# A change to a kernel

A Trainium2 kernel in raw Bass. Each change is traced through the code before it is run; then its result is given, and at the end why.

## The inputs

From the reference program:

~~~python
D_MODEL = 1024
BATCH = 1
SEQ = 512
DEPTH = 1
GDN_HEADS = 8
GDN_DK = 128
GDN_DV = 128
GDN_CONV = 4
GDN_CHUNK = 64
DSA_HEADS = 8
DSA_KV_HEADS = 2
DSA_DH = 128
IDX_HEADS = 8
IDX_DIM = 64
TOPK_MAX = 256
Q_BLOCK = 128
D_FF = 2816
FFN_CONV = 3
EPS = 1e-6
GDN_QK_W = GDN_HEADS * GDN_DK
GDN_V_W = GDN_HEADS * GDN_DV
GDN_CONV_CH = 2 * GDN_QK_W + GDN_V_W
DSA_Q_W = DSA_HEADS * DSA_DH
DSA_KV_W = DSA_KV_HEADS * DSA_DH
IDX_Q_W = IDX_HEADS * IDX_DIM
IN_SPLITS = (GDN_CONV_CH, GDN_V_W, GDN_HEADS, GDN_HEADS,
             DSA_Q_W, DSA_KV_W, DSA_KV_W, IDX_Q_W, IDX_DIM, IDX_HEADS,
             D_MODEL, D_MODEL)
N_IN = GDN_CONV_CH + GDN_V_W + 2 * GDN_HEADS + DSA_Q_W + 2 * DSA_KV_W + IDX_Q_W + IDX_DIM + IDX_HEADS + 2 * D_MODEL
DEPTH_2 = 2
N_A = DEPTH_2 // 2
N_B = DEPTH_2 - N_A
RMS_EPS = 1e-6
FOX_HEADS = 16
FOX_HEAD_DIM = D_MODEL // FOX_HEADS
FOX_WIDTH = FOX_HEADS * FOX_HEAD_DIM
MLA_HEADS = 16
MLA_NOPE = 64
MLA_ROPE = 32
MLA_V = 64
def setup_inputs(seed=0):
    out = dict(first_inputs(seed))
    for name, value in second_inputs(seed + 1).items():
        if name != "x":
            out[name + "_2"] = value
    return out
def setup_inputs(seed=0):
    import zlib
    import numpy as np
    out = dict(_drawn_inputs(seed))
    spreads = {}
    factors = {'gdn_norm_g': 6.115,
     'idx_k_norm_g': 5.148,
     'branch_gate_b': 8.0,
     'norm2_g': 3.099,
     'ffn_conv_b': 2.92,
     'attn_norm_2': 4.992,
     'ffn_norm_2': 2.843,
     'kv_norm_2': 8.0,
     'ckv_norm_2': 8.0,
     'cq_norm_2': 8.0,
     'final_norm_2': 2.79}
    for name, (base, spread) in spreads.items():
        noise = np.random.default_rng([zlib.crc32(name.encode()), seed]).standard_normal(out[name].shape)
        drawn = base * np.exp(spread * noise) if base else spread * noise
        out[name] = __import__('jax').numpy.asarray(drawn.astype(out[name].dtype))
    for name, factor in factors.items():
        out[name] = (out[name] * factor).astype(out[name].dtype)
    return out
~~~

## The kernel

This version passes the check below. Parts that the changes do not touch are left out, as marked.

~~~python
from contextlib import ExitStack
import numpy as np
import concourse.bass as bass
from concourse import mybir
F32 = mybir.dt.float32
F32R = mybir.dt.float32r
BF16 = mybir.dt.bfloat16
I32 = mybir.dt.int32
ACT = mybir.ActivationFunctionType
ALU = mybir.AluOpType
AX = mybir.AxisListType.X
P = 128
# ... lines 13 to 19 left out
GH = 8
# ... lines 21 to 29 left out
SEGS = [("misc", 1, 8), ("gk", 8, 8), ("gq", 8, 8), ("gv", 8, 8), ("zga", 16, 8),
# ... lines 31 to 36 left out
BASE, KT, CNT = {}, {}, {}
_n = 0
for _name, _c, _k in SEGS:
    BASE[_name], CNT[_name], KT[_name] = _n, _c, _k
    _n += _c
PANELS = _n
KT_OF = [k for _, c, k in SEGS for _ in range(c)]
# ... lines 44 to 55 left out
NORMS = {"norm1": (8, "x", True), "ikn": (0, "h", True), "norm2": (8, "x", True), "final1": (0, "h", True),
# ... lines 57 to 65 left out
XR, YR, YH, SQ, NROW, NTMP, NHI = {}, {}, {}, {}, {}, {}, {}
# ... lines 67 to 86 left out
def build(nc, I, out):
    with ExitStack() as ctx:
        def sb(name, shape, dt=F32):
            return ctx.enter_context(nc.sbuf_tensor("b_" + name, shape, dt))
        def sem(name):
            return ctx.enter_context(nc.semaphore(name))
# ... lines 93 to 116 left out
        pb = [ctx.enter_context(nc.psum_tensor(f"bank{i}", [P, T], F32)) for i in range(8)]
# ... lines 118 to 126 left out
        def V(name, c=0, rows=slice(0, P)):
            if isinstance(c, int):
                return vec[rows, VO[name] + c:VO[name] + c + 1]
            return vec[rows, bass.ds(c + VO[name], 1)]
# ... lines 131 to 150 left out
        w_hi, w_lo, mm_done, out_free = sem("panel_hi"), sem("panel_lo"), sem("products_done"), sem("bank_read")
# ... lines 152 to 158 left out
        def wait(eng, s, v, base=0):
            if isinstance(v, int) and v <= 0:
                return
            eng.wait_ge(s, v + base if base else v)
# ... lines 163 to 170 left out
        def load(sp, seg, after=None):
            kt, base = KT[seg], BASE[seg]
            def step(n, t, q, r):
# ... lines 174 to 179 left out
        def split_hi(act, n, half, par, kt):
            act.wait_ge(w_raw[par], (half + 1) * 16)
            cols = slice(0, kt * P)
            if n in PARTED:
                act.wait_ge(p_mm, PARTED.index(n) + 1)
                act.activation(wh[:, par, 0:CUT * P], raw[:, par, 0:CUT * P], ACT.Copy).then_inc(p_hi, 1)
                cols = slice(CUT * P, kt * P)
            wait(act, mm_done, n - 1)
            act.activation(wh[:, par, cols], raw[:, par, cols], ACT.Copy).then_inc(w_hi, 1)
        def split_lo(dve, n, half, par, kt):
            dve.wait_ge(w_hi, n + 1)
            cols = slice(CUT * P if n in PARTED else 0, kt * P)
            dve.tensor_tensor(wl[:, par, cols], raw[:, par, cols], wh[:, par, cols].bitcast(F32),
                              ALU.subtract).then_inc(w_lo, 1)
# ... lines 194 to 207 left out
        def split_and(eng, split, seg, post, post_first=False):
            base = BASE[seg]
            def step(n, t, q, r):
                par = (base + r) % 2
                if split is split_lo and n + 2 in PARTED:
                    split_part_lo(eng, n + 2)
                if post is not None and post_first:
                    post(n, t, q, r, pb[par])
                if not isinstance(n, int):
                    split(eng, n + 2, q + ((base + r) // 2 + 1), par, KT[seg])
                elif n + 2 < PANELS:
                    split(eng, n + 2, (n + 2) // 2, par, KT_OF[n + 2])
                if post is not None and not post_first:
                    post(n, t, q, r, pb[par])
            each_panel(eng, seg, step)
        def products(pe, seg, hi, lo, tile0=0, ready=None, between=None, first=0):
            kt, base = KT[seg], BASE[seg]
            def step(n, t, q, r):
# ... lines 226 to 246 left out
        def split_first(eng, split, seg, post):
            def step(n, t, q, r):
# ... lines 249 to 252 left out
        def products_first(pe, seg, hi, lo, tile0=0, ready=None):
            def step(n, t, q, r):
# ... lines 255 to 259 left out
        def slice_k(pe, n, par, k, kt, hi, lo, tile0, free=None):
# ... lines 261 to 300 left out
        def norm_pool(pool, name):
# ... lines 302 to 305 left out
            if dst != "h":
                hi, lo, rdy = (xh, xl, x_ready) if dst == "x" else (yh, yl, y_ready)
# ... lines 308 to 333 left out
        def norm_act(act, name):
            cnt, dst, own = NORMS[name]
            hi = xh if dst == "x" else yh
# ... lines 337 to 340 left out
        def late_place(name):
            hi, lo, rdy, base = (xh, xl, x_ready, XR) if NORMS[name][1] == "x" else (yh, yl, y_ready, YR)
            return hi, lo, rdy, base[name], 2 if name == "cqn" else 0
        def late_hi(act, name, t, src, gain=None):
            hi, _, _, _, t0 = late_place(name)
            act.activation(tile_of(hi, t + t0 if t0 else t), src, ACT.Copy, scale=V(gain or name, t)).then_inc(n_hi, 1)
        def late_lo(dve, name, t, src, gain=None):
            hi, lo, rdy, base, t0 = late_place(name)
# ... lines 349 to 417 left out
        ra_, rb2 = row2[:, 0:NB], row2[:, NB:2 * NB]
# ... lines 419 to 430 left out
        def hidden_dve(dve, l, ch, norm=None):
            first, _ = PAIRS[ch]
            side = {0: 0, 1: FT}
            def post(n, t, q, r, bank):
# ... lines 435 to 442 left out
                scaled = raws[r] if l == "c" else dst
# ... lines 444 to 535 left out
        def conv_load(sp, seg):
            def step(n, t, q, r):
# ... lines 538 to 632 left out
        def conv_act(act):
            for m in range(ZGA + ALONE):
# ... lines 635 to 647 left out
                if 3 <= m < 27:
                    c, hd, bank = m - 3, (m - 3) % 8, pb[2 + (m - 3) % 2]
                    act.wait_ge(g_tr, c + 1)
                    if c < 16:
                        for b in range(NB):
                            at = GH * b + hd
                            last = act.activation(junk[c % 2][:, B(b)], bank[:, B(b)], ACT.Square,
                                                  accum_out=ss[:, c // 8, at:at + 1])
# ... lines 656 to 714 left out
        def conv_dve(dve):
            for m in range(ZGA + ALONE):
# ... lines 717 to 762 left out
                if m in (11, 19):
                    dve.wait_ge(g_rh, 1 + (m == 19))
                    at = 2 * (m == 19)
# ... lines 766 to 945 left out
        def gdn_dve(dve):
# ... lines 947 to 949 left out
            for i in range(GITER):
# ... lines 951 to 953 left out
                for lv, l in enumerate(LV):
                    for s in range(2):
# ... lines 956 to 958 left out
                        dve.tensor_tensor(odd, odd, packed(b[1][:, 0:256], l), ALU.subtract).then_inc(g_tu, 1)
                    if lv == 0 and three:
                        gate(PAIR0[i])
                for c in range(NB):
                    for s in range(2):
                        hd, b = 2 * i + s, gbanks(s)
                        if c > 0:
# ... lines 966 to 968 left out
                            dve.tensor_tensor(uu[s][:, B(c)], uu[s][:, B(c)], b[0][:, 0:P], ALU.add).then_inc(g_vn, 1)
                    for s in range(2):
# ... lines 971 to 976 left out
                        else:
                            dve.wait_ge(g_S, i * 6 + (2 * (c - 1) + s + 1))
                            dve.scalar_tensor_tensor(out=state[:, s, :], in0=state[:, s, :], scalar=dl[:, c, hd:hd + 1],
                                                     in1=b[1][:, 0:P], op0=ALU.mult, op1=ALU.add).then_inc(g_S, 1)
# ... lines 981 to 999 left out
        i_mean, i_key, i_sq, i_s, i_r, i_acc, i_cs, i_qh, i_z, i_kh, i_kl = (
            sem("idx_" + n) for n in "mean key_steps squares dots relu summed causal q_hi zeros k_hi k_lo".split())
        SCORES = [(i, 2 * j + s) for j in range(4) for s in range(2) for i in (3, 2, 1)]
        IDX = BASE["idx"]
        DKV, DQS, GB = BASE["dkv"], BASE["dqs"], BASE["gb"]
        vraw = [take((17 + g) * T, T) for g in range(2)]
        vD = operands("dsa_v", arena_at + 4 * 23 * T, 2, NB, 2 * P)
        pTd = operands("dsa_pT", arena_at + 4 * 27 * T, 2, 1280)
# ... lines 1008 to 1015 stand in the diff
        COL = {3: 0, 2: 1, 0: 2, 1: 3}
        GROUPS = [(3,), (2, 0), (1,)]
        TURNED = ((pb[5][:, :], 0, 512), (pb[6][:, :], 512, 512), (pb[4][:, 256:512], 1024, 256))
        def spot(i):
            return {3: pb[2][:, 0:512], 2: pb[3][:, 0:384], 0: pb[3][:, 384:512], 1: pb[4][:, 0:256]}[i]
        def projected(p):
            return DS[:, 16, :] if p == 0 else DS[:, 8 + p - 5, :] if p < 9 else DS[:, p - 9, :]
        def index_pe(pe):
            def dot(u):
                i, hh = SCORES[u]
                wait(pe, i_r, u - 2)
                s_, j, half, nk = pb[2 + u % 3][:, 0:(i + 1) * P], hh // 2, hh % 2, (i + 1) * P
                pe.matmul(s_, iqh[:, j, B(i)], ikh[:, half, 0:nk], start=True, stop=False)
                pe.matmul(s_, iqh[:, j, B(i)], ikl[:, half, 0:nk], start=False, stop=False)
                pe.matmul(s_, iql[:, j, B(i)], ikh[:, half, 0:nk], start=False, stop=True).then_inc(i_s, 1)
            for p in range(17):
# ... lines 1032 to 1051 left out
                if p == 11:
                    for g in range(2):
# ... lines 1054 to 1056 left out
                        m.then_inc(d_vt, 1)
        def index_act(act):
            for p in range(17):
# ... lines 1060 to 1063 left out
                if p == 3:
                    act.wait_ge(i_key, 2)
                    act.wait_ge(i_z, 2)
                    for half in range(2):
                        rows = slice(64 * half, 64 * half + 64)
                        act.activation(ikh[rows, half, :], ikn[rows, :], ACT.Copy).then_inc(i_kh, 1)
                if 4 <= p < 7:
                    for u in range(8 * (p - 4), 8 * (p - 4) + 8):
                        act.wait_ge(i_s, u + 1)
                        wait(act, i_acc, u - 2)
                        nk = (SCORES[u][0] + 1) * P
                        act.activation(rl[:, u % 3, 0:nk], pb[2 + u % 3][:, 0:nk], ACT.Relu).then_inc(i_r, 1)
# ... lines 1076 to 1111 left out
        def index_dve(dve):
            for p in range(7):
# ... lines 1114 to 1130 left out
                if p >= 4:
                    for u in range(8 * (p - 4), 8 * (p - 4) + 8):
                        i, hh = SCORES[u]
                        dve.wait_ge(i_r, u + 1)
                        nk, w = (i + 1) * P, mT[:, i, 2, hh:hh + 1]
# ... lines 1136 to 1165 left out
        DFILL, DDONE = {}, {}
# ... lines 1167 to 1177 left out
        def dsa_pe(pe):
            def panel_slices(some):
                for t, k in some:
                    n = GB + t
                    if t < 8:
                        slice_k(pe, n, n % 2, k, 8, xh, xl, 0)
                    else:
                        pe.wait_ge(y_ready, YR["gb"] + k + 1)
                        slice_k(pe, n, n % 2, k, 8, yh, yl, 0)
            def dots(h_):
                for j, group in enumerate(GROUPS):
                    wait(pe, d_m, 3 * h_ - 2 + j)
                    for i in group:
                        m = pe.matmul(spot(i), DS[:, h_, B(i)], DS[:, 8 + h_ // 4, 0:(i + 1) * P], start=True, stop=True)
                    m.then_inc(d_s, 1)
            def turn(h_, t):
                p = dsa_p[h_ % 2]
                if t == 0:
                    pe.wait_ge(d_n, h_ + 1)
                    wait(pe, d_tl, 3 * h_)
# ... lines 1198 to 1203 left out
                if t == 2:
                    if h_ + 1 < 8:
                        pe.wait_ge(d_m, 3 * h_ + 6)
                    for i in range(2, 4):
                        m = pe.transpose(pb[4][:, B(i)], p[:, POFF[i] + 2 * P:POFF[i] + 3 * P], ident)
                m.then_inc(d_pt, 1)
            def values(h_, j):
                c0, n = (0, 512, 1024, 896)[j], T - j * P
                if j == 0:
                    wait(pe, d_y, h_)
                    pe.wait_ge(d_vl, 2)
                pe.wait_ge(d_tl, 3 * h_ + (0, 1, 2, 1)[j] + 1)
# ... lines 1216 to 1219 left out
                if j == 2:
                    m.then_inc(d_o, 1)
            pe.wait_ge(out_free, DQS + 8)
            pe.wait_ge(i_r, len(SCORES))
            for h_ in range(-1, 8):
# ... lines 1225 to 1230 left out
                panel_slices(DFILL[h_][1])
                if h_ >= 0:
                    turn(h_, 2)
                panel_slices(DFILL[h_][2])
# ... lines 1235 to 1237 left out
                panel_slices(DFILL[h_][3])
                if h_ >= 0:
                    values(h_, 2)
            panel_slices(DTAIL)
        def gb_gate(act, t):
            act.wait_ge(mm_done, GB + t + 1)
            if t == 0:
                act.wait_ge(i_key, 3)
# ... lines 1246 to 1265 stand in the diff
                    act.dma_start(h[:, h_ - 1, :], I["x"][h_ - 1]).then_inc(s_xt[h_ - 1], 16)
                if h_ in DDONE:
                    t = DDONE[h_]
                    split_hi(act, GB + t + 2, (GB + t + 2) // 2, (GB + t) % 2, 8)
# ... lines 1270 to 1276 stand in the diff
                    dve.wait_ge(out_free, GB + t + 1)
# ... lines 1278 to 1284 stand in the diff
                            wait(dve, d_pt, 3 * h_)
                        for i in group:
                            nk = (i + 1) * P
# ... lines 1288 to 1319 stand in the diff
                    pool.tensor_tensor(yl[:, t, :], sgb[t], yh[:, t, :].bitcast(F32), ALU.subtract).then_inc(y_ready, 1)
        frow, frow2, frow3 = (take((24 + j) * T, T) for j in range(3))
        dec_hi, dec_lo = operands("fox_decay_hi", arena_at + 4 * 27 * T, T), operands("fox_decay_lo", arena_at + 4 * 28 * T, T)
        QA, KA = operands("fox_qa", arena_at + 4 * 24 * T, 3, T), operands("fox_ka", arena_at + 4 * 27 * T, 3, T)
        QB = operands("fox_qb", arena_at + 4 * 3 * T, 3, T)
# ... lines 1325 to 1362 stand in the diff
        cs, rt = take(20480, T), take(20992, T)
        ang, kf, ri32 = take(8192, T), take(8704, T), take(9216, T).bitcast(I32)
        posi = take(9728, T).bitcast(I32)
        h_s, h_m, h_e, h_n, h_t, h_th, h_tl, h_o, h_y = d_s, d_m, d_e, d_n, d_pt, d_th, d_tl, d_o, d_y
        h_hot, h_b, h_f = (sem("heads_" + n) for n in "one_hot lower_half y_lo".split())
        v_mm, v_hi, v_lo = sem("v_products"), sem("v_hi"), sem("v_lo")
        k_mm, k_ev, k_ea = sem("k_products"), sem("k_copied_dve"), sem("k_copied_act")
        c_n, c_hi, c_lo = sem("ckv_normed"), sem("ckv_hi"), sem("ckv_lo")
        hm, hs, hr = (take(21504 + 8 * j, 2, 4) for j in range(3))
        causal = mats[:, MO["zero0"]:MO["zero0"] + NB, :].rearrange("p a b -> p (a b)")
        class Heads:
            def __init__(self, name, first, scale, q, k, v, p, hi, lo, y, tmp, kt, operand, nxt):
                self.name, self.first, self.scale = name, first, scale
                self.q, self.k, self.v, self.p, self.hi, self.lo, self.y, self.tmp = q, k, v, p, hi, lo, y, tmp
                self.kt, self.operand, self.nxt = kt, operand, nxt
                thirds = [0, (kt + 2) // 3, kt - kt // 4 if kt == 8 else 4, kt]
                self.fill = {}
                for h_ in range(-1, 13):
# ... lines 1381 to 1387 stand in the diff
                if h_ >= 16:
                    return BASE[self.nxt] + h_ - 16
                return BASE["uqb"] + h_ - 1 if self.name == "mla" else BASE["fqk"] + h_
        HALF = [slice(0, 64), slice(64, 128)]
        vF_ = operands("fox_v", arena_at + 4 * 8 * T, NB, 16, P)
        pTf = operands("fox_pT", arena_at + 4 * 35 * T, 2, 1280)
        fox_p = [take(30 * T + 1280 * r, 1280) for r in range(2)]
        FOX = Heads("fox", 8, 0.125, None, None, vF_, fox_p,
# ... lines 1396 to 1402 left out
        MLA = Heads("mla", 24, 96.0 ** -0.5, qM3, lambda h_: kM[:, h_, :], vM_, mla_p,
                    [xh[:, 0, :], xh[:, 1, :], pT2[:, 0, :]], [xl[:, 0, :], xl[:, 1, :], pT2[:, 1, :]],
                    [ssq[:, :], rrow[:, :]], take(41 * T, T), 6, (xh, xl, 2), "mo")
        def heads_pe(pe, A):
            def panel_slices(some):
                for hp, k in some:
                    n = A.panel(hp)
                    if hp < 16:
                        slice_k(pe, n, n % 2, k, A.kt, *A.operand)
                    else:
                        pe.wait_ge(h_f, A.first // 2 + k - 3)
                        slice_k(pe, n, n % 2, k, 8, yh, yl, 0)
            def dots(h_):
                g = A.first + h_
# ... lines 1417 to 1425 stand in the diff
                        s_, nk = spot(i), slice(0, (i + 1) * P)
                        if A.name == "fox":
                            pe.matmul(s_, QA[:, h_ % 3, B(i)], KA[:, h_ % 3, nk], start=True, stop=False)
                            m = pe.matmul(s_, QB[:, h_ % 3, B(i)], KB_[h_ % 3][:, nk], start=False, stop=True)
                        else:
                            m = pe.matmul(s_, A.q[h_ % 3][:, B(i)], A.k(h_)[:, nk], start=True, stop=True)
                    m.then_inc(h_s, 1)
            def turn(h_, t):
                g, p = A.first + h_, A.p[h_ % 2]
                if t == 0:
                    pe.wait_ge(h_n, g + 1)
                    wait(pe, h_tl, 3 * g)
                    for i in range(4):
                        m = pe.transpose(pb[5][:, B(i)], p[:, POFF[i]:POFF[i] + P], ident)
                if t == 1:
                    for i in range(1, 4):
                        m = pe.transpose(pb[6][:, B(i - 1)], p[:, POFF[i] + P:POFF[i] + 2 * P], ident)
                    m = pe.transpose(pb[6][:, B(3)], p[:, POFF[3] + 3 * P:POFF[3] + 4 * P], ident)
                if t == 2:
                    pe.wait_ge(h_tl, 3 * g + 1)
# ... lines 1446 to 1448 left out
            def values(h_, j):
                g, t, c0 = A.first + h_, (0, 1, 2, 1)[j], (0, 0, 0, 384)[j]
                if j == 0:
                    wait(pe, h_y, g)
                pe.wait_ge(h_tl, 3 * g + t + 1)
                n, v = T - j * P, A.v[:, j, h_, :]
                pe.matmul(pb[7][:, j * P:T], v, A.hi[t][:, c0:c0 + n], start=(j == 0), stop=False)
                m = pe.matmul(pb[7][:, j * P:T], v, A.lo[t][:, c0:c0 + n], start=False, stop=(j == 2))
                if j == 2:
                    m.then_inc(h_o, 1)
            for h_ in range(-1, 16):
                if h_ + 1 < 16:
                    dots(h_ + 1)
                panel_slices(A.fill[h_][0])
# ... lines 1463 to 1465 left out
                panel_slices(A.fill[h_][1])
                if h_ >= 0:
                    turn(h_, 2)
                    for j in (0, 1, 3):
                        values(h_, j)
# ... lines 1471 to 1477 stand in the diff
            if h_ >= 3:
# ... lines 1479 to 1493 stand in the diff
        def heads_act(act, A):
            for h_ in range(-1, 17):
                g = A.first + h_
                p, c = A.p[(h_ + 1) % 2], (h_ + 1) % 2
                def exps(j):
                    act.wait_ge(h_m, 3 * (g + 1) + j + 1)
                    for i in GROUPS[j]:
                        at, col = p[:, POFF[i]:POFF[i] + (i + 1) * P], slice(COL[i], COL[i] + 1)
                        m = act.activation(at, at, ACT.Exp, bias=hm[:, c, col], scale=-1.0, accum_out=hs[:, c, col])
                    m.then_inc(h_e, 1)
                def turned(t):
                    bank, w = ((5, 512), (6, 512), (5, 256))[t]
                    act.wait_ge(h_t, 3 * g + t + 1)
                    act.activation(A.hi[t][:, 0:w], pb[bank][:, 0:w], ACT.Copy).then_inc(h_th, 1)
                if h_ >= 1:
# ... lines 1509 to 1528 stand in the diff
                    act.wait_ge(h_y, g)
                    act.activation(yh[:, h_ // 2 - 1, :], A.y[(h_ // 2 - 1) % 2], ACT.Copy).then_inc(yh_done, 1)
        def project(dve, A, h_):
            n = A.panel(h_)
            bank = pb[n % 2]
            dve.wait_ge(mm_done, n + 1)
            if A.name == "mla":
                if h_ >= 3:
# ... lines 1537 to 1551 stand in the diff
                        dve.wait_ge(h_s, 3 * (g + 1) + j + 1)
                        if j == 0:
                            wait(dve, h_t, 3 * g)
                        for i in group:
# ... lines 1556 to 1583 stand in the diff
            pool.drain()
            pool.tensor_copy(QB[HI64, h_ % 3, :], mats[HI64, MO["hot"], h_:h_ + 1].broadcast_to([64, T])).then_inc(h_hot, 1)
            pool.drain()
        def fox_zeros(pool):
            pool.wait_ge(n_ms, NROW["final1"] + 2)
            pool.drain()
            for r in range(3):
                pool.tensor_scalar(KB_[r].rearrange("p (c t) -> p c t", t=P), rep(ident, NB), 0.0, None, ALU.mult).then_inc(i_z, 1)
            pool.drain()
        def heads_pool(pool, A):
# ... lines 1594 to 1600 stand in the diff
                    project_pool(pool, h_ + 2)
                if h_ + 4 < 18:
                    n = A.panel(h_ + 4)
                    pool.wait_ge(w_lo, n)
                    split_lo(pool, n, n // 2, n % 2, KT_OF[n])
                if A.name == "fox" and 0 <= h_ and h_ + 3 < 16:
                    one_hot(pool, h_ + 3)
                if h_ >= 2 and h_ % 2 == 0:
                    t = h_ // 2 - 1
                    pool.wait_ge(yh_done, YH[{"fox": "foxo", "mla": "mlao"}[A.name]] + t + 1)
                    pool.tensor_tensor(yl[:, t, :], A.y[t % 2], yh[:, t, :].bitcast(F32), ALU.subtract).then_inc(h_f, 1)
        def token_products(pe, n, x, first, last, banks, freed=None, ready=None):
            pe.wait_ge(w_lo, n + 1)
# ... lines 1614 to 1632 left out
        def v_hi_act(act, A, n, half, banks, col=None):
            if A.name == "fox":
                act.wait_ge(n_dg, NROW["final1"] + 1)
            for b in range(NB):
                if b < NB - 1:
                    act.wait_ge(v_mm, V_BEFORE[A.name] + 3 * half + b + 1)
                else:
                    act.wait_ge(mm_done, n + 1)
                act.activation(v_tile(A, b, half, 0), by_head(pb[banks[b]][:, :]), ACT.Copy,
                               scale=1.0 if col is None else col[:, b:b + 1]).then_inc(v_hi, 1)
        def v_lo_dve(dve, A, n, half, banks, col=None):
            for b in range(NB):
                dve.wait_ge(v_hi, VH_BEFORE[A.name] + 4 * half + b + 1)
                hi, lo, src = v_tile(A, b, half, 0).bitcast(F32), v_tile(A, b, half, 1), by_head(pb[banks[b]][:, :])
# ... lines 1647 to 1651 left out
                m.then_inc(out_free if A.name == "fox" or b == NB - 1 else v_lo, 1)
        V_BEFORE, VH_BEFORE = {"fox": 0, "mla": 6}, {"fox": 0, "mla": 8}
        VB, VB0 = [2, 3, 4, 5], [4, 5, 2, 3]
# ... lines 1655 to 1660 left out
        r_ang, r_cs, r_kr, r_k0, r_kall = (
            sem("mla_" + n) for n in "angles sines k_rope k_rope0 k_rope_all".split())
        LO, HI64 = slice(0, 64), slice(64, 128)
# ... lines 1664 to 1697 left out
        def _(pool):
# ... lines 1699 to 1713 left out
            for t in range(8):
                m = SQ["c2dn"] + 2 * t
                for k, total in ((0, ssq[:, :]), (1, ssq2)):
# ... lines 1717 to 1720 left out
                    else:
                        pool.wait_ge(ssq_done, m + k - 1)
                        pool.tensor_tensor(total, total, sqb[:, k, :], ALU.add).then_inc(ssq_done, 1)
# ... lines 1724 to 1741 left out
            for q in range(1, 16):
                pool.tensor_copy(kM[HI64, q, :], kM[HI64, 0, :]).then_inc(r_kall, 1)
# ... lines 1744 to 1752 left out
        def _(act):
# ... lines 1754 to 1760 left out
            act.activation(identb[:, :], ident, ACT.Copy).then_inc(s_maskb, 1)
            act.activation(maskTb[:, :], M("maskT"), ACT.Copy).then_inc(s_maskb, 1)
            act.activation(selR[0:8, :, :], ident[0:8, 0:8].unsqueeze(2).broadcast_to([8, GH, P]), ACT.Copy).then_inc(g_sel, 1)
# ... lines 1764 to 1767 left out
            for t in range(GBF):
                split_hi(act, GB + t + 2, (GB + t + 2) // 2, (GB + t) % 2, 8)
                gb_gate(act, t)
            dsa_act(act)
            split_and(act, split_hi, "wout", square_h(act, "wout", "norm2"))
            act.wait_ge(s_gain, 1)
            for ch in range(3):
                hidden_act(act, "c", ch)
                split_and(act, split_hi, f"c{ch}dn",
# ... lines 1777 to 1786 stand in the diff
            act.dma_start(posi, I["pos"].broadcast_to([P, T])).then_inc(s_pos, 16)
            for ch in range(3):
                hidden_act(act, "s", ch)
                split_and(act, split_hi, f"s{ch}dn", square_h(act, "s2dn", "kvn") if ch == 2 else None)
                if ch == 0:
                    act.wait_ge(r_ang, 1)
                    act.activation(cs, ang, ACT.Sin).then_inc(r_cs, 1)
            def kva_post(n, t, q, r, bank):
                if t < 2:
                    act.wait_ge(mm_done, BASE["kva"])
                    for k in range(4 * t, 4 * t + 4):
                        late_hi(act, "an1", k, h[:, k, :])
            split_and(act, split_hi, "kva", kva_post)
            act.wait_ge(out_free, BASE["kva"] + 3)
            act.wait_ge(mm_done, BASE["kva"] + 3)
# ... lines 1802 to 1804 left out
            act.activation(kM[HI64, 0, :], pb[2][HI64, :], ACT.Copy).then_inc(r_k0, 1)
            def dq_post(n, t, q, r, bank):
                if t == 4:
                    for k in range(2):
                        act.wait_ge(c_n, k + 1)
                        act.activation(xh[:, k, :], ckr[:, k, :], ACT.Copy).then_inc(c_hi, 1)
# ... lines 1811 to 1814 left out
            def uk_post(n, t, q, r, bank):
                for o in range(NB):
                    k_tile_wait(act, n, t, o)
                    act.activation(kM[LO, 8 * t + 2 * o, :], pb[KB[t][o]][LO, :], ACT.Copy).then_inc(k_ea, 1)
# ... lines 1819 to 1828 left out
        def _(dve):
            for t in range(DT):
# ... lines 1831 to 1833 left out
                else:
                    dve.wait_ge(first_sum, t)
                    dve.tensor_tensor(ssq[:, :], ssq[:, :], kF[:, t, :], ALU.add).then_inc(first_sum, 1)
# ... lines 1837 to 1840 left out
            for t in range(DT + 1):
# ... lines 1842 to 1846 left out
                if t >= 1:
                    dve.wait_ge(n_hi, t)
                    dve.tensor_tensor(xl[:, t - 1, :], tmpb[:, (t - 1) % 2, :], xh[:, t - 1, :].bitcast(F32),
                                      ALU.subtract).then_inc(x_ready, 1)
# ... lines 1851 to 1865 left out
            dve.tensor_scalar(ra_, pb[7][:, 0:NB], 1.0 / D, EPS, ALU.mult, ALU.add).then_inc(n_ev, 1)
# ... lines 1867 to 1871 left out
            dve.tensor_scalar(rb2, rb2, 1.0 / D, EPS, ALU.mult, ALU.add).then_inc(n_ev, 1)
# ... lines 1873 to 1875 left out
            dve.tensor_tensor(blk(diag[:, :]), rep(ident, NB), bc(rb2, P), ALU.mult).then_inc(n_dg, 1)
            def final_h(t):
                dve.scalar_tensor_tensor(out=tile_of(h, t), in0=tile_of(h, t), scalar=V("final1", t),
                                         in1=pb[7][:, :], op0=ALU.mult, op1=ALU.mult)
            def fv0_post(n, t, q, r, bank):
# ... lines 1881 to 1886 left out
                    final_h(t - 2)
                if t == 3:
                    v_lo_dve(dve, FOX, n, 0, VB, rb2)
            split_and(dve, split_lo, "fv0", fv0_post)
            def ff_post(n, t, q, r, bank):
# ... lines 1892 to 1899 stand in the diff
                if t == 3:
                    v_lo_dve(dve, FOX, n, 1, VB, rb2)
            split_and(dve, split_lo, "fv1", fv1_post)
# ... lines 1903 to 1908 stand in the diff
            for ch in range(3):
                hidden_dve(dve, "s", ch, "fn0" if ch == 0 else None)
                split_and(dve, split_lo, f"s{ch}dn", add_to_h(dve, "kvn") if ch == 2 else add_to_h(dve), True)
                if ch == 0:
                    rope_dve(dve)
# ... lines 1914 to 2120 left out
        for ch, (first, cnt) in enumerate(PAIRS):
# ... lines 2122 to 2179 left out
~~~

## The check

Each version is built for the chip and then run in the instruction-level simulator with its race detector on. The run must end, and the outputs must be finite and agree with the reference within bounds. A version can fail by a data race, a semaphore race, a deadlock, NaN or inf, wrong values, a read of memory that it has not written, or a refusal by the build. The simulator fills memory that was never written with NaN and refuses most reads of bytes that still belong to an earlier tile.

## Change 1, to the kernel above

~~~diff
--- before.py
+++ after.py
@@ -1008,8 +1008,8 @@
         sgb = [take((12 + j) * T, T) for j in range(5)] + [take((39 + j) * T, T) for j in range(3)]
         dsa_p = [take(34 * T + 1280 * r, 1280) for r in range(2)]
         dm, ds_, dr = (take(21664 + 8 * j, 2, 4) for j in range(3))
-        d_vt, d_vr, d_vh, d_vl, d_s, d_m, d_e, d_r, d_n, d_pt, d_th, d_tl, d_o, d_y = (
-            sem("att_" + n) for n in "v_turned v_raw v_hi v_lo logits maxima exps reciprocals normalised turned turned_hi "
+        d_vt, d_vr, d_vh, d_vl, d_s, d_m, d_e, d_n, d_pt, d_th, d_tl, d_o, d_y = (
+            sem("att_" + n) for n in "v_turned v_raw v_hi v_lo logits maxima exps normalised turned turned_hi "
             "turned_lo out gated".split())
         DSCALE = 128.0 ** -0.5
         POFF = {3: 0, 2: 512, 0: 896, 1: 1024}
@@ -1246,20 +1246,28 @@
             act.activation(sgb[t], pb[(GB + t) % 2][:, :], ACT.Tanh, bias=V("gbb", t), scale=0.5).then_inc(out_free, 1)
         def dsa_act(act):
             for h_ in range(-1, 9):
+                p, c = dsa_p[(h_ + 1) % 2], (h_ + 1) % 2
+                def exps(j):
+                    act.wait_ge(d_m, 3 * h_ + 4 + j)
+                    for i in GROUPS[j]:
+                        at, col_ = p[:, POFF[i]:POFF[i] + (i + 1) * P], slice(COL[i], COL[i] + 1)
+                        m = act.activation(at, at, ACT.Exp, bias=dm[:, c, col_], scale=-1.0, accum_out=ds_[:, c, col_])
+                    m.then_inc(d_e, 1)
+                def turned(t):
+                    bank, c0, w = TURNED[t]
+                    act.wait_ge(d_pt, 3 * h_ + t + 1)
+                    act.activation(pTd[:, 0, c0:c0 + w], bank, ACT.Copy).then_inc(d_th, 1)
                 if h_ + 1 < 8:
-                    p, c = dsa_p[(h_ + 1) % 2], (h_ + 1) % 2
-                    for j, group in enumerate(GROUPS):
-                        act.wait_ge(d_m, 3 * h_ + 4 + j)
-                        for i in group:
-                            nk, col_ = (i + 1) * P, slice(COL[i], COL[i] + 1)
-                            at = p[:, POFF[i]:POFF[i] + nk]
-                            m = act.activation(at, at, ACT.Exp, bias=dm[:, c, col_], scale=-1.0, accum_out=ds_[:, c, col_])
-                        m.then_inc(d_e, 1)
+                    exps(0)
                 if 0 <= h_ < 8:
                     wait(act, d_o, h_)
-                    for t, (bank, c0, w) in enumerate(TURNED):
-                        act.wait_ge(d_pt, 3 * h_ + t + 1)
-                        act.activation(pTd[:, 0, c0:c0 + w], bank, ACT.Copy).then_inc(d_th, 1)
+                    turned(0)
+                    turned(1)
+                if h_ + 1 < 8:
+                    exps(1)
+                    exps(2)
+                if 0 <= h_ < 8:
+                    turned(2)
                 if h_ >= 1:
                     act.wait_ge(gate_mul, h_)
                     act.activation(yh[:, h_ - 1, :], sgb[h_ - 1], ACT.Copy).then_inc(yh_done, 1)
@@ -1270,7 +1278,12 @@
                     gb_gate(act, t)
         def dsa_dve(dve):
             for h_ in range(-1, 9):
-                c = (h_ + 1) % 2
+                p, c = dsa_p[(h_ + 1) % 2], (h_ + 1) % 2
+                def low(t):
+                    bank, c0, w = TURNED[t]
+                    dve.wait_ge(d_th, 3 * h_ + t + 1)
+                    dve.tensor_tensor(pTd[:, 1, c0:c0 + w], bank, pTd[:, 0, c0:c0 + w].bitcast(F32), ALU.subtract)\
+                        .then_inc(d_tl, 1)
                 if h_ >= 1:
                     t = h_ - 1
                     dve.wait_ge(d_o, h_)
@@ -1278,7 +1291,6 @@
                     dve.scalar_tensor_tensor(out=sgb[t], in0=sgb[t], scalar=1.0, in1=pb[7][:, :], op0=ALU.add, op1=ALU.mult)\
                         .then_inc(d_y, 1)
                 if h_ + 1 < 8:
-                    p = dsa_p[c]
                     for j, group in enumerate(GROUPS):
                         dve.wait_ge(d_s, 3 * h_ + 4 + j)
                         if j == 0:
@@ -1288,32 +1300,30 @@
                             m = dve.tensor_tensor_reduce(p[:, POFF[i]:POFF[i] + nk], spot(i), mask[:, i, 0:nk], -DSCALE, -FILL,
                                                          ALU.add, ALU.min, dm[:, c, COL[i]:COL[i] + 1])
                         m.then_inc(d_m, 1)
-                for t, (bank, c0, w) in enumerate(TURNED):
-                    if 0 <= h_ < 8:
-                        dve.wait_ge(d_th, 3 * h_ + t + 1)
-                        dve.tensor_tensor(pTd[:, 1, c0:c0 + w], bank, pTd[:, 0, c0:c0 + w].bitcast(F32), ALU.subtract)\
-                            .then_inc(d_tl, 1)
-                    if t == 0 and h_ + 1 < 8:
-                        dve.wait_ge(d_e, 3 * h_ + 6)
-                        wait(dve, d_n, h_)
-                        dve.reciprocal(dr[:, c, :], ds_[:, c, :]).then_inc(d_r, 1)
+                if 0 <= h_ < 8:
+                    low(0)
+                    low(1)
                 if h_ >= 1:
                     t = h_ - 1
                     dve.wait_ge(d_y, h_)
                     dve.scalar_tensor_tensor(out=sgb[t], in0=sgb[t], scalar=0.5, in1=h[:, t, :], op0=ALU.mult, op1=ALU.add)\
                         .then_inc(gate_mul, 1)
-                if h_ in DDONE:
-                    n = GB + DDONE[h_] + 2
-                    dve.wait_ge(w_lo, n)
-                    split_lo(dve, n, n // 2, n % 2, 8)
+                if 0 <= h_ < 8:
+                    low(2)
+                if h_ + 1 < 8:
+                    dve.wait_ge(d_e, 3 * h_ + 6)
+                    dve.reciprocal(dr[:, c, :], ds_[:, c, :])
+                    dve.drain()
+                    for i in (3, 2, 0, 1):
+                        at = p[:, POFF[i]:POFF[i] + (i + 1) * P]
+                        m = dve.tensor_scalar(at, at, dr[:, c, COL[i]:COL[i] + 1], None, ALU.mult)
+                    m.then_inc(d_n, 1)
         def dsa_pool(pool):
             for h_ in range(0, 10):
-                if h_ < 8:
-                    pool.wait_ge(d_r, h_ + 1)
-                    for i in (3, 2, 0, 1):
-                        p = dsa_p[h_ % 2][:, POFF[i]:POFF[i] + (i + 1) * P]
-                        m = pool.tensor_scalar(p, p, dr[:, h_ % 2, COL[i]:COL[i] + 1], None, ALU.mult)
-                    m.then_inc(d_n, 1)
+                if h_ - 1 in DDONE:
+                    n = GB + DDONE[h_ - 1] + 2
+                    pool.wait_ge(w_lo, n)
+                    split_lo(pool, n, n // 2, n % 2, 8)
                 if h_ >= 2:
                     t = h_ - 2
                     pool.wait_ge(yh_done, t + 1)
@@ -1325,38 +1335,47 @@
         KB_ = [operands(f"fox_kb{r}", arena_at + 4 * T * at, T) for r, at in enumerate((6, 40, 41))]
         qk = ssq[:, :]
         h_qk, h_ql, h_kb = (sem("fox_" + n) for n in "qk_hi q_lo kb".split())
-        f_1, f_2 = sem("decay_a"), sem("decay_b")
+        f_1, f_2, f_3 = sem("decay_a"), sem("decay_b"), sem("decay_rows")
         R16 = slice(0, 16)
-        def decay_act(act):
-            act.wait_ge(f_1, 1)
-            act.activation(frow2[R16, :], frow[R16, :], ACT.Abs)
-            act.drain()
-            act.activation(frow2[R16, :], frow2[R16, :], ACT.Exp, scale=-1.0).then_inc(f_2, 1)
-            act.wait_ge(f_1, 2)
-            act.activation(frow2[R16, :], frow2[R16, :], ACT.Ln).then_inc(f_2, 1)
-        def decay_dve(dve):
-            dve.wait_ge(out_free, BASE["ff"] + 1)
-            dve.tensor_scalar(frow[R16, :], frow[R16, :], V("foxb", 0, R16), None, ALU.add).then_inc(f_1, 1)
-            dve.memset(frow3[R16, :], 1.0)
-            dve.wait_ge(f_2, 1)
-            dve.tensor_scalar(frow2[R16, :], frow2[R16, :], 1.0, None, ALU.add).then_inc(f_1, 1)
-            dve.tensor_scalar(frow[R16, :], frow[R16, :], 0.0, None, ALU.min)
-            dve.wait_ge(f_2, 2)
-            dve.drain()
-            dve.tensor_tensor(frow2[R16, :], frow[R16, :], frow2[R16, :], ALU.subtract)
-            dve.drain()
-            dve.tensor_tensor_scan(frow[R16, :], frow3[R16, :], frow2[R16, :], 0.0, ALU.mult, ALU.add)
-            dve.drain()
-            dve.tensor_scalar(dec_hi[R16, :], frow[R16, :], -8.0, None, ALU.mult)
-            dve.drain()
-            dve.scalar_tensor_tensor(out=dec_lo[R16, :], in0=frow[R16, :], scalar=-8.0, in1=dec_hi[R16, :].bitcast(F32),
-                                     op0=ALU.mult, op1=ALU.subtract)
-            dve.drain()
-            dve.wait_ge(i_z, 5)
+        def decay_act(act, step):
+            if step == 0:
+                act.wait_ge(f_1, 1)
+                act.activation(frow2[R16, :], frow[R16, :], ACT.Abs)
+                act.drain()
+                act.activation(frow2[R16, :], frow2[R16, :], ACT.Exp, scale=-1.0).then_inc(f_2, 1)
+            if step == 1:
+                act.wait_ge(f_1, 2)
+                act.activation(frow2[R16, :], frow2[R16, :], ACT.Ln).then_inc(f_2, 1)
+        def decay_dve(dve, step):
+            if step == 0:
+                dve.wait_ge(out_free, BASE["ff"] + 1)
+                dve.tensor_scalar(frow[R16, :], frow[R16, :], V("foxb", 0, R16), None, ALU.add).then_inc(f_1, 1)
+                dve.memset(frow3[R16, :], 1.0)
+            if step == 1:
+                dve.wait_ge(f_2, 1)
+                dve.tensor_scalar(frow2[R16, :], frow2[R16, :], 1.0, None, ALU.add).then_inc(f_1, 1)
+                dve.tensor_scalar(frow[R16, :], frow[R16, :], 0.0, None, ALU.min)
+            if step == 2:
+                dve.wait_ge(f_2, 2)
+                dve.drain()
+                dve.tensor_tensor(frow2[R16, :], frow[R16, :], frow2[R16, :], ALU.subtract)
+                dve.drain()
+                dve.tensor_tensor_scan(frow[R16, :], frow3[R16, :], frow2[R16, :], 0.0, ALU.mult, ALU.add)
+                dve.drain()
+                dve.tensor_scalar(dec_hi[R16, :], frow[R16, :], -8.0, None, ALU.mult)
+                dve.drain()
+                dve.scalar_tensor_tensor(out=dec_lo[R16, :], in0=frow[R16, :], scalar=-8.0, in1=dec_hi[R16, :].bitcast(F32),
+                                         op0=ALU.mult, op1=ALU.subtract).then_inc(f_1, 1)
+        def decay_pool(pool):
+            pool.wait_ge(f_1, 3)
+            pool.wait_ge(i_z, 5)
             for r in range(3):
-                dve.tensor_copy(KB_[r][64:80, :], dec_hi[R16, :])
-                m = dve.tensor_copy(KB_[r][96:112, :], dec_lo[R16, :])
-            m.then_inc(f_1, 1)
+                pool.drain()
+                pool.tensor_copy(KB_[r][64:80, :], dec_hi[R16, :])
+                pool.drain()
+                m = pool.tensor_copy(KB_[r][96:112, :], dec_lo[R16, :])
+            m.then_inc(f_3, 1)
+            pool.drain()
         kM = take(0, 16, T)
         cqr, ckr = take(8192, 6, T), take(16384, 2, T)
         rck = take(17408, T)
@@ -1381,7 +1400,7 @@
                     self.fill[h_] = [[(h_ + 3, k_) for k_ in range(a, b)] for a, b in zip(thirds, thirds[1:])]
                 self.fill[13] = [[(16, 0)], [(16, 1), (16, 2)], [(16, 3)]]
                 self.fill[14] = [[(16, 4)], [(16, 5)], [(17, 0)]]
-                self.fill[15] = [[], [(17, 1)], [(17, 2)]]
+                self.fill[15] = [[(17, 1)], [(17, 2)], [(17, 3)]]
             def panel(self, h_):
                 if self.name == "mla" and h_ == 0:
                     return BASE["uqa"]
@@ -1417,9 +1436,9 @@
                 pe.wait_ge(out_free, (BASE["uv1"] if A.name == "mla" and h_ == 0 else A.panel(h_)) + 1)
                 if A.name == "fox":
                     pe.wait_ge(h_hot, h_ + 1)
-                    pe.wait_ge(h_qk, 3 * h_ + 3)
+                    pe.wait_ge(h_qk, 2 * h_ + 2)
                     pe.wait_ge(h_ql, h_ + 1)
-                    pe.wait_ge(h_kb, 2 * h_ + 2)
+                    pe.wait_ge(h_kb, 3 * h_ + 3)
                 for j, group in enumerate(GROUPS):
                     wait(pe, h_m, 3 * g - 2 + j)
                     for i in group:
@@ -1471,7 +1490,7 @@
                 panel_slices(A.fill[h_][2])
                 if h_ >= 0:
                     values(h_, 2)
-            panel_slices([(17, 3), (17, 4), (17, 5), (16, 6), (17, 6), (16, 7), (17, 7)])
+            panel_slices([(17, 4), (17, 5), (16, 6), (17, 6), (16, 7), (17, 7)])
         def project_act(act, h_):
             c = h_ % 3
             act.wait_ge(out_free, FOX.panel(h_) + 1)
@@ -1479,15 +1498,16 @@
                 act.wait_ge(h_s, 3 * (FOX.first + h_) - 6)
             act.activation(QA[LO, c, :], qk[LO, :], ACT.Copy).then_inc(h_qk, 1)
             act.activation(KA[HI64, c, :], qk[HI64, :], ACT.Copy).then_inc(h_qk, 1)
-            act.activation(KA[LO, c, :], qk[HI64, :], ACT.Copy).then_inc(h_qk, 1)
         def project_dve(dve, h_):
-            dve.wait_ge(h_qk, 3 * h_ + 1)
+            dve.wait_ge(h_qk, 2 * h_ + 1)
             dve.tensor_tensor(QA[HI64, h_ % 3, :], qk[LO, :], QA[LO, h_ % 3, :].bitcast(F32), ALU.subtract).then_inc(h_ql, 1)
         def project_pool(pool, h_):
             c = h_ % 3
             pool.drain()
-            pool.wait_ge(h_qk, 3 * h_ + 3)
+            pool.wait_ge(h_qk, 2 * h_ + 2)
             pool.tensor_tensor(KB_[c][LO, :], qk[HI64, :], KA[HI64, c, :].bitcast(F32), ALU.subtract).then_inc(h_kb, 1)
+            pool.drain()
+            pool.tensor_copy(KA[LO, c, :], KA[HI64, c, :]).then_inc(h_kb, 1)
             pool.drain()
             pool.tensor_copy(QB[LO, c, :], QA[LO, c, :]).then_inc(h_kb, 1)
             pool.drain()
@@ -1509,20 +1529,27 @@
                     act.wait_ge(h_o, g)
                     wait(act, h_y, g - 1)
                     act.activation(A.tmp[HALF[0], :], pb[7][HALF[1], :], ACT.Copy).then_inc(h_b, 1)
-                if A.name == "fox" and h_ + 2 < 16:
+                early = A.name == "fox" and h_ + 2 < 16
+                if early:
                     project_act(act, h_ + 2)
-                if h_ + 4 < 18:
-                    n = A.panel(h_ + 4)
-                    split_hi(act, n, n // 2, n % 2, KT_OF[n])
-                if h_ + 1 < 16:
+                    exps(0)
+                    exps(1)
+                elif h_ + 1 < 16:
+                    if h_ + 4 < 18:
+                        n = A.panel(h_ + 4)
+                        split_hi(act, n, n // 2, n % 2, KT_OF[n])
                     exps(0)
                 if 0 <= h_ < 16:
                     wait(act, h_o, g)
                     turned(0)
                     turned(1)
                 if h_ + 1 < 16:
-                    exps(1)
+                    if not early:
+                        exps(1)
                     exps(2)
+                if early and h_ + 4 < 18:
+                    n = A.panel(h_ + 4)
+                    split_hi(act, n, n // 2, n % 2, KT_OF[n])
                 if 0 <= h_ < 16:
                     turned(2)
                 if h_ >= 2 and h_ % 2 == 0:
@@ -1537,15 +1564,34 @@
                     dve.wait_ge(h_s, 3 * (A.first + h_) - 6)
                 dve.tensor_tensor(A.q[h_ % 3], bank[:, :], cs, ALU.mult).then_inc(out_free, 1)
             else:
-                wait(dve, h_qk, 3 * h_)
-                wait(dve, h_kb, 2 * h_)
+                wait(dve, h_qk, 2 * h_)
+                wait(dve, h_kb, 3 * h_)
                 wait(dve, h_ql, h_)
                 dve.tensor_tensor(qk, bank[:, :], rrow[:, :], ALU.mult).then_inc(out_free, 1)
         def heads_dve(dve, A):
             for h_ in range(-1, 17):
                 g, c = A.first + h_, (h_ + 1) % 2
                 p = A.p[c]
-                if h_ + 2 < 16:
+                def low(t):
+                    bank, w = ((5, 512), (6, 512), (5, 256))[t]
+                    dve.wait_ge(h_th, 3 * g + t + 1)
+                    dve.tensor_tensor(A.lo[t][:, 0:w], pb[bank][:, 0:w], A.hi[t][:, 0:w].bitcast(F32), ALU.subtract)\
+                        .then_inc(h_tl, 1)
+                def halves():
+                    p_, s = (h_ - 1) // 2, (h_ - 1) % 2
+                    dve.wait_ge(h_b, g - 8)
+                    if s == 0 and p_ >= 2:
+                        dve.wait_ge(h_f, A.first // 2 + p_ - 5)
+                    dve.tensor_tensor(A.y[p_ % 2][HALF[s], :], pb[7][HALF[0], :], A.tmp[HALF[0], :], ALU.add).then_inc(h_y, 1)
+                def scaled():
+                    dve.wait_ge(h_e, 3 * (g + 1) + 3)
+                    dve.reciprocal(hr[:, c, :], hs[:, c, :])
+                    dve.drain()
+                    for i in (3, 2, 0, 1):
+                        at = p[:, POFF[i]:POFF[i] + (i + 1) * P]
+                        m = dve.tensor_scalar(at, at, hr[:, c, COL[i]:COL[i] + 1], None, ALU.mult)
+                    m.then_inc(h_n, 1)
+                if A.name == "mla" and h_ + 2 < 16:
                     project(dve, A, h_ + 2)
                 for j, group in enumerate(GROUPS):
                     if h_ + 1 < 16:
@@ -1556,28 +1602,21 @@
                             m = dve.tensor_tensor_reduce(p[:, POFF[i]:POFF[i] + (i + 1) * P], spot(i), causal[:, (3 - i) * P:T],
                                                          -A.scale, -FILL, ALU.add, ALU.min, hm[:, c, COL[i]:COL[i] + 1])
                         m.then_inc(h_m, 1)
-                    if j == 0 and h_ >= 1:
-                        p_, s = (h_ - 1) // 2, (h_ - 1) % 2
-                        dve.wait_ge(h_b, g - 8)
-                        if s == 0 and p_ >= 2:
-                            dve.wait_ge(h_f, A.first // 2 + p_ - 5)
-                        dve.tensor_tensor(A.y[p_ % 2][HALF[s], :], pb[7][HALF[0], :], A.tmp[HALF[0], :], ALU.add)\
-                            .then_inc(h_y, 1)
+                    if j == (2 if A.name == "fox" else 0) and h_ >= 1:
+                        halves()
                 if A.name == "fox" and h_ + 2 < 16:
                     project_dve(dve, h_ + 2)
                 if 0 <= h_ < 16:
-                    for t, (bank, w) in enumerate(((5, 512), (6, 512), (5, 256))):
-                        dve.wait_ge(h_th, 3 * g + t + 1)
-                        dve.tensor_tensor(A.lo[t][:, 0:w], pb[bank][:, 0:w], A.hi[t][:, 0:w].bitcast(F32), ALU.subtract)\
-                            .then_inc(h_tl, 1)
+                    low(0)
+                    low(1)
+                    if A.name == "mla" or h_ >= 13:
+                        low(2)
                 if h_ + 1 < 16:
-                    dve.wait_ge(h_e, 3 * (g + 1) + 3)
-                    dve.reciprocal(hr[:, c, :], hs[:, c, :])
-                    dve.drain()
-                    for i in (3, 2, 0, 1):
-                        at = p[:, POFF[i]:POFF[i] + (i + 1) * P]
-                        m = dve.tensor_scalar(at, at, hr[:, c, COL[i]:COL[i] + 1], None, ALU.mult)
-                    m.then_inc(h_n, 1)
+                    scaled()
+                if 0 <= h_ < 13 and A.name == "fox":
+                    low(2)
+                if A.name == "fox" and h_ + 3 < 16:
+                    project(dve, A, h_ + 3)
         def one_hot(pool, h_):
             if h_ >= 3:
                 pool.wait_ge(h_s, 3 * (FOX.first + h_) - 6)
@@ -1594,7 +1633,7 @@
             if A.name == "fox":
                 for h_ in range(3):
                     one_hot(pool, h_)
-                pool.wait_ge(f_1, 3)
+                decay_pool(pool)
                 project_pool(pool, 0)
             for h_ in range(-1, 17):
                 if A.name == "fox" and h_ + 2 < 16:
@@ -1777,10 +1816,15 @@
                           square_h(act, "c2dn", "an0", "an0f", "final1") if ch == 2 else None)
             split_and(act, split_hi, "fv0", lambda n, t, q, r, bank: v_hi_act(act, FOX, n, 0, VB, rb2) if t == 3 else None)
             split_and(act, split_hi, "ff", None)
-            decay_act(act)
-            split_and(act, split_hi, "fv1", lambda n, t, q, r, bank: v_hi_act(act, FOX, n, 1, VB, rb2) if t == 3 else None)
+            decay_act(act, 0)
+            def fv1_act(n, t, q, r, bank):
+                if t == 0:
+                    decay_act(act, 1)
+                if t == 3:
+                    v_hi_act(act, FOX, n, 1, VB, rb2)
+            split_and(act, split_hi, "fv1", fv1_act)
             split_hi(act, BASE["fqk"] + 2, BASE["fqk"] // 2 + 1, BASE["fqk"] % 2, 8)
-            act.wait_ge(f_1, 3)
+            act.wait_ge(f_3, 1)
             project_act(act, 0)
             heads_act(act, FOX)
             split_and(act, split_hi, "fo", square_h(act, "fo", "fn0"))
@@ -1892,8 +1936,10 @@
                 dve.wait_ge(mm_done, n + 1)
                 dve.tensor_tensor(frow, bank[:, :], rrow[:, :], ALU.mult).then_inc(out_free, 1)
             split_and(dve, split_lo, "ff", ff_post)
-            decay_dve(dve)
+            decay_dve(dve, 0)
             def fv1_post(n, t, q, r, bank):
+                if t < 2:
+                    decay_dve(dve, t + 1)
                 final_h(t + 2)
                 if t < 2:
                     final_h(6 + t)
@@ -1903,6 +1949,7 @@
             split_lo(dve, BASE["fqk"] + 2, BASE["fqk"] // 2 + 1, BASE["fqk"] % 2, 8)
             project(dve, FOX, 0)
             project_dve(dve, 0)
+            project(dve, FOX, 1)
             heads_dve(dve, FOX)
             split_and(dve, split_lo, "fo", add_to_h(dve, "fn0"), True)
             late_diag(dve, "fn0", D)
~~~

### Trace

**Step 1. Hunks in diff order.**
- Semaphores: `d_r` goes. The names string loses "reciprocals", leaving 13 targets and 13 names.
- `dsa_act`: order becomes `exps(0)`, `turned(0)`, `turned(1)`, `exps(1)`, `exps(2)`, `turned(2)`. Touches `d_m, d_e, d_pt, d_th, d_o`, `pTd`, banks 4 to 6.
- `dsa_dve`: lows reordered; scaling now on VectorE, after the reciprocal (`dr`, `dsa_p`, `d_n`). The panel split leaves.
- `dsa_pool`: takes the panel split (`w_lo`, `wl`), loses the scaling.
- Decay: split into steps; the copies into `KB_` go to `decay_pool`; new `f_3`.
- `fill[15]` and the tail list in `heads_pe` shift.
- `project_*`: `h_qk` 3 to 2 per head, `h_kb` 2 to 3; `KA[LO]` written by Pool.
- `heads_act`: Fox gets `exps(0)`, `exps(1)` early and a late split.
- `heads_dve`: Fox projects h+3 at the end, `halves` after the maxima, `low(2)` after `scaled` for h<13.
- Callers: decay steps in fv1, `f_3` wait, extra `project(dve, FOX, 1)`.

**Step 2. DSA, can the new orders block each other?** h=-1: ACT waits `d_m` 1, 2, 3, giving `d_e`=3. VectorE waits `d_e >= 3*h_+6`=3, scales, `d_n`=1. h=0: VectorE makes maxima of head 1 after `d_s` 4..6. PE `turn(0,0)` needs `d_n` 1, present. ACT: `exps(0)` at `d_m` 4, `turned(0)` and `turned(1)` at `d_pt` 1, 2, `exps(1)`, `exps(2)` at `d_m` 5, 6, `turned(2)` at `d_pt` 3. PE's `turn(0,2)` waits `d_m` 6, which VectorE raises before `low(0)`. `low(2)` needs `d_th` 3, then scaling needs `d_e` 6, already issued by ACT. At h=7 there are no exps or scaling and `d_n` stays 8, which Fox expects (`h_n >= g+1` = 9 for its first head). No cycle in the printed lines.

**Step 3. DSA data hazards.** `dr` is written by `reciprocal` and read as a pointer scalar by the next instruction, a read the Trainium skill's VectorE page warns is stale without a wait. `dve.drain()` stands between. `ds_[c]` for head h+1 is overwritten only after `d_m 3h+4`, and VectorE reached that after reading the old value two trips back. Maxima overwrite `p` after `wait(dve, d_pt, 3*h_)`, so head h-1's transposes are over. `pTd` hi is rewritten after `d_o >= h`.

**Step 4. DSA banks.** Bank 4 holds `spot(1)` in columns 0:256 and the third turn in 256:512. Maxima read it before `d_m 3h+6`; the transpose waits for that; ACT then VectorE read in turn by `d_th`; the next `dots` come after `values(h,2)`, which waits `d_tl 3h+3`. All four accesses are serial. Bank 5 is released to `turn(h+1,0)` by `wait(pe, d_tl, 3*h_)`. No collision, as each reader pair has a semaphore.

**Step 5. Two engines raising `w_lo`.** Could a wait be met by the wrong increment? Entering, Pool has `pool.wait_ge(w_lo, n)`. Leaving, the next VectorE split after the gb panels needs `w_hi`, whose ACT instruction waits `mm_done` through the first wout panel. That panel reads `yh, yl` up to `y_ready YR["gb"]+8`, raised by Pool at h_=9 after its own splits (h_-1 reaches 8 at h_=9, before the y part). Ordered. `DDONE` itself is left out; the argument uses only that its keys lie within the loop. Pool's split in trip h+1 waits on ACT's trip h, as does its `yh_done` wait, so the y tiles are not held behind anything later in ACT. What slices the hidden DFILL holds cannot be checked.

**Step 6. Decay.** VectorE step 0: `f_1`=1. ACT step 0: `f_2`=1 after Abs, drain, Exp. fv1 t=0: ACT splits, waits `f_1` 2; VectorE splits (needs only that `w_hi`), waits `f_2` 1, raises `f_1` 2. ACT Ln, `f_2`=2. t=1: VectorE step 2, drain, then `f_1`=3. The `min` on `frow` follows Abs's completion, and the later drain covers it before use. Meanwhile are slots 24 to 28 reused in fv1? `vF_` spans slots 8 to 23, `fox_p` 30 to 34, `pTf` 35 to 39; `QA` (24 to 26) and `KA` (27 to 29) wait.

`KA[.,0]` overlaps `dec_hi`, and `QA[LO,0]` overlaps `frow`. ACT's first write follows `act.wait_ge(f_3, 1)`, raised by Pool's last copy, each copy being preceded by a drain. Pool's own `KA[LO,0]` write follows a drain as well. `i_z` 5 covers the zeros, made on the same queue. PE sees the decay rows through `h_kb`, raised later on Pool after drains.

**Step 7. `KA[LO]` on Pool.** Source `KA[HI64]` is already the rounded f32r value that ACT formerly made again, so the values are equal. Operands are SBUF, starts 64 and 0; no PSUM touches Pool. Different cores write and read here, which the GPSIMD page warns about. The source comes from ACT under `h_qk 2h+2`, and drains surround the copy. Reuse: head h overwrites head h-3, and ACT waited `h_s 3(8+h)-6` before the `h_qk` that Pool waits. PE waits `h_qk 2h+2` and `h_kb 3h+3`; head 0 gives 2 and 3, head 15 gives 32 and 48. Every printed user matches.

**Step 8. Fox projections.** Before the loop: heads 0 and 1. `project(1)` waits `h_qk` 2, `h_kb` 3, `h_ql` 1, all of head 0. Trip -1 projects 2, trip 12 projects 15: sixteen in all. Trip h needs panel h+3, made in PE's trip h by `fill[h]`, the last part after `values(h,3)`. That needs `h_tl 3g+2` and `h_y g`, both earlier in VectorE's trip. `h_kb 3(h+3)` needs Pool's `project_pool(h+2)` in trip h, whose `h_qk` comes from the start of ACT's trip h, where `out_free` for h+2 was raised in VectorE's trip h-1. It closes without a circle. `qk` is thus free of readers when overwritten.

**Step 9. Fox ACT against VectorE.** Middle trip h=5, g=13. ACT: `h_o` 13, tmp, `project_act(7)`, exps(0), exps(1) at `h_m` 43, 44; turned at `h_t` 40, 41; exps(2) at 45; split of panel 9, needing panel 7 finished in PE's trip 4; turned(2) at `h_t` 42. VectorE: maxima, `halves` at `h_b` 5, `project_dve(7)`, low(0), low(1), scaled at `h_e` 45, low(2) at `h_th` 42, project 8. `turn(5,2)` needs `h_tl` 40 only. Nothing waits forward. Trip 13: `low(2)` precedes `scaled`, and ACT's order serves both. Trips 14 to 16 skip splitting in both versions. MLA's `elif` covers every h<=13, so no split is lost, and its VectorE order is as before.

**Step 10. Panel 17.** Slices: 0; then 1, 2, 3; tail 4, 5, 6, 7. Panel 16: 0 to 5, then 6, 7. Each appears once, and 16 finishes first. `(17,3)` needs y tile 3, made in Pool's trip 8. Its bank was released by project 15 in trip 12.

**Step 11. Weighing.** No fault was found. The riskiest new access is `KA[LO, 0]`/`QA[LO, 0]` over the decay rows, closed by `act.wait_ge(f_3, 1)`; next is the shared `w_lo`, closed by `pool.wait_ge(w_lo, n)` and the `y_ready` chain. What remains is the hidden `DDONE`/`DFILL` and the hidden Pool code. The forecast is a pass.

Verdict before the run: it passes the check (chance of passing: 84 in 100).

### Result

The version passed the check. It also gave the right result on a Trainium2 chip.

## Why change 1 passed

A near version failed with a data race:

~~~text
RaceCondition: Single-core race (core 0)
READ(b_arena) without proper synchronization with prior op WRITE(b_arena) which is DVE instruction #1015, but this READ is only synchronized with DVE instructions through #1014.
Prior Instruction I-6857 : DVE TensorScalarPtr out=[dt.float32@b_arena_set+12288:[[21888, 16], [1, 512]]] in=[dt.float32@b_arena_set+12288:[[21888, 16], [1, 512]], 0] op0=AluOpType.min reverse0=False op1=AluOpType.bypass reverse1=False apply_transpose=False is_tensor_scalar_addr=False is_scalar_tensor_tensor=False is_tensor_tensor_scan=False negate_second_output=False 
[cut]
~~~

From that version to this one:

~~~diff
--- before.py
+++ after.py
@@ -1358,4 +1358,5 @@
             if step == 2:
                 dve.wait_ge(f_2, 2)
+                dve.drain()
                 dve.tensor_tensor(frow2[R16, :], frow[R16, :], frow2[R16, :], ALU.subtract)
                 dve.drain()
~~~

The place that broke in the near version is VectorE's decay work, now cut into steps. Step 1 raises `f_1` to 2 on the add and only then issues the `ALU.min` on `frow`, which increments nothing. ACT's `Ln` answers that add, so `dve.wait_ge(f_2, 2)` proves the add complete but says nothing of the `min`. Step 2 then reads `frow` in `ALU.subtract`.

The deciding rule is that the consumer's wait, or an explicit drain before the consumer, must cover the producer. It comes from the VectorE page (its DRAIN does not make a same-engine read-after-write safe) and from the message. The passing line is `dve.drain()` between the wait and the subtraction. The earlier kernel held the same pair of lines.

Without it, the message names the `min` as #1015 and says the read is synchronized only through #1014, likely the add. Its offset 12288 equals 24 * 512, the place of `frow`. The reader is not printed; it is likely the `frow` input of the subtraction. `final_h` and split instructions now stand between, which orders nothing for the checker. The page measured one intervening op as enough on the chip; the near version on a chip is not run.

The `KB_` copies are closed by `f_1` 3 and Pool drains, and ACT's write of `QA[LO, 0]` over `frow` by `act.wait_ge(f_3, 1)`.

The trace in hindsight. The forecast was right. Step 6 decided it: it followed `f_1` and `f_2` and said the later drain covers the `min` before use, which is exactly what the near run shows. Step 11 ranked other accesses as riskier and left this one out.

Step 7 has one false phrase, "Different cores write and read here": ACT writes the source `KA[HI64]`, and cores are counted from each operand's start, so the copy reads and writes on the same cores.

Step 5 rested on the hidden `DDONE` and `DFILL`, and step 9's "needs `h_tl` 40 only" on a turn whose remaining lines are left out. The pass settles both for the simulator, and the chip run gave the right result.

To carry over. When straight-line VectorE code is cut into steps, check each instruction issued after the last increment: a later semaphore wait answers only the increment before it, so its reader needs a drain or its own wait.
